# A change to a kernel

A Trainium2 kernel in raw Bass. Each change is traced through the code before it is run; then its result is given, and at the end why.

## The inputs

From the reference program:

~~~python
D_MODEL = 1024
BATCH = 1
SEQ = 512
DEPTH = 2
N_HEADS = 16
N_KV_GROUPS = 2
HEADS_PER_GROUP = N_HEADS // N_KV_GROUPS
HEAD_DIM = 64
N_KV_PARTS = 6
N_BRANCH = 3
L_CMP = 32
STRIDE_CMP = 16
L_SLC = 64
N_SEL = 16
WINDOW = 512
Q_CHUNK = 64
CONV_WIDTH = 31
FFN_HIDDEN = -(-(8 * D_MODEL) // (3 * 256)) * 256
EPS = 1e-6
NEG = -1e30
FORCE = 1e9
CHUNK = 64
N_MEM = 256
A_GROUPS = 4
A_GROUP_DIM = 128
A_WIDTH = A_GROUPS * A_GROUP_DIM
A_BLOCK = 128
FOX_HEADS = 8
FOX_HEAD_DIM = 64
FOX_WIDTH = FOX_HEADS * FOX_HEAD_DIM
Q_BLOCK = 128
POOL_WINDOWS = (2, 4, 8, 16)
POOL_GROUP_DIM = 128
POOL_WIDTH = len(POOL_WINDOWS) * POOL_GROUP_DIM
CONV_WIDTH_2 = 512
CONV_K = 3
MIX_WIDTH = 1024
EVEN_IN = 2 * A_WIDTH + 3 * FOX_WIDTH + FOX_HEADS
ODD_IN = POOL_WIDTH + 3 * CONV_WIDTH_2
XA_HEADS = 4
XA_HEAD_DIM = 128
XA_WIDTH = XA_HEADS * XA_HEAD_DIM
D_FF = -(-(8 * D_MODEL) // (3 * 256)) * 256
N_EVEN = (DEPTH + 1) // 2
N_ODD = DEPTH // 2
_drawn_inputs = setup_inputs
def setup_inputs(seed=0):
    out = dict(first_inputs(seed))
    for name, value in second_inputs(seed + 1).items():
        if name != "x":
            out[name + "_2"] = value
    return out
def setup_inputs(seed=0):
    import zlib
    import numpy as np
    out = dict(_drawn_inputs(seed))
    spreads = {}
    factors = {'a_ln_b': 2.719,
     'cmp_pos_k': 8.0,
     'b_norm': 3.994,
     'g_xa_2': 8.0,
     'g_mem_2': 5.565,
     'xa_gq_2': 8.0,
     'xa_gk_2': 8.0,
     'e_g_qn_2': 6.368,
     'e_g_kn_2': 5.733,
     'o_s_pool_2': 3.029}
    for name, (base, spread) in spreads.items():
        noise = np.random.default_rng([zlib.crc32(name.encode()), seed]).standard_normal(out[name].shape)
        drawn = base * np.exp(spread * noise) if base else spread * noise
        out[name] = __import__('jax').numpy.asarray(drawn.astype(out[name].dtype))
    for name, factor in factors.items():
        out[name] = (out[name] * factor).astype(out[name].dtype)
    return out
~~~

## The kernel

This version passes the check below. Parts that the changes do not touch are left out, as marked.

~~~python
from contextlib import ExitStack
import numpy as np
import concourse.bass as bass
from concourse import mybir
F32 = mybir.dt.float32
FR = mybir.dt.float32r
ALU = mybir.AluOpType
ACT = mybir.ActivationFunctionType
AXX = mybir.AxisListType.X
P = 128
S = 512
NT = S // P
D = 1024
KD = D // P
F = 2816
KF = F // P
HALF = 64
HEADS = 16
FOX = 8
XAH = 4
MEM = 256
TAPS = 31
NCMP = 31
LCMP = 32
STRIDE = 16
EPS = 1e-6
NEG = -1e30
BIG = 3e38
# ... lines 29 to 33 left out
RING_BANKS = 4
# ... lines 35 to 49 left out
    def __init__(self, sem):
        self.sem, self.total = sem, 0
    def reserve(self, n):
        base = self.total
        self.total += n
        return base
def after(eng, signal, value):
    if isinstance(value, int) and value <= 0:
        return
    eng.wait_ge(signal.sem, value)
# ... lines 60 to 70 left out
        self.at = 16512
# ... lines 72 to 84 left out
        self.ssq = self.place("ssq", [P, S])
        self.square_at = self.at
        self.square = self.place("square", [P, 2, S])
        self.pre = self.place("pre", [P, 2, S])
        self.up_at = self.at
        self.up = self.place("up", [P, 2, S])
        self.cols = self.place("cols", [P, NCOLS + KD])
        self.sq = {n: self.place(n, [P, P]) for n in SQUARES}
        self.small = self.place("small", [P, 256])
        self.eps = self.place("eps", [P, 1])
        self.arena0 = self.at
        self.at += ARENA * 1024
        self.psum = ctx.enter_context(nc.psum_tensor("psum", [P, 8, S], F32))
# ... lines 98 to 101 left out
        self.banks_freed = self.flag("banks_freed")
# ... lines 103 to 106 left out
    def place(self, name, shape, dtype=F32, offset=None):
# ... lines 108 to 113 left out
        return self.nc.alloc_sbuf_tensor_at(name, shape, dtype, offset=offset)
    def arena(self, name, kib, shape, dtype=F32):
        return self.place(name, shape, dtype, offset=int(self.arena0 + kib * 1024))
    def flag(self, name):
        if name not in self.flags:
            self.flags[name] = Signal(self.ctx.enter_context(self.nc.semaphore(name)))
        return self.flags[name]
    def col(self, name, i=0):
        return self.cols[:, bass.ds(AT[name] + i, 1)]
# ... lines 123 to 159 left out
    def gpsimd(self, pool):
        pass
    def scalar(self, act):
        pass
    def vector(self, dve):
        pass
    def tensor(self, pe):
        pass
# ... lines 168 to 180 left out
    def gpsimd(self, pool):
        c = self.c
        pool.memset(c.eps[:], EPS).then_inc(self.eps_set.sem, 1)
        for k, n in enumerate(SQUARES):
            pool.dma_start(c.sq[n][:], c.dram["squares"][k]).then_inc(c.consts.sem, 16)
    def scalar(self, act):
        act.sem_inc(self.c.weights_high.sem, SLOTS)
        act.wait_ge(self.cols_in.sem, 16)
        act.wait_ge(self.eps_set.sem, 1)
# ... lines 190 to 194 left out
        fn, mix, both = (slice(AT[n], AT[n] + KD) for n in ("final_norm", "g_mix", "fn_mix"))
        dve.tensor_tensor(cols[:, both], cols[:, fn], cols[:, mix], ALU.mult).then_inc(self.gains_merged.sem, 1)
    def tensor(self, pe):
        pe.sem_inc(self.c.panels_used.sem, SLOTS)
class FirstPanels(Stage):
    def __init__(self, c):
        self.c = c
    def scalar(self, act):
        for n in range(SLOTS, 2 * SLOTS):
            self.c.split_high(act, n, 1, n)
        act.wait_ge(self.c.consts.sem, 16 * len(SQUARES))
    def vector(self, dve):
        for n in range(SLOTS, 2 * SLOTS):
            self.c.split_low(dve, n, 1, n)
        dve.wait_ge(self.c.consts.sem, 16 * len(SQUARES))
    def tensor(self, pe):
        pe.wait_ge(self.c.consts.sem, 16 * len(SQUARES))
class Prepare(Stage):
    def __init__(self, c, gain, norm=None):
        self.c, self.gain, self.norm = c, gain, norm
        self.high, self.ready = c.flag("x_high"), c.flag("x_ready")
        self.high0, self.ready0 = self.high.reserve(KD), self.ready.reserve(KD)
# ... lines 217 to 263 left out
    def __init__(self, c, source, now=False):
        self.c, self.source, self.now, self.step = c, source, now, 0
        c.last_norm = self
        self.stat, self.root, self.done = c.flag("stat"), c.flag("root_s"), c.flag("rstd_s")
# ... lines 268 to 292 left out
    def tensor(self, pe):
        if self.now:
            self.sums(pe)
            self.along(pe)
    def scalar(self, act):
        c = self.c
        act.wait_ge(self.stat.sem, self.stat0 + 1)
        after(act, self.done, self.done0)
        c.nc.scalar.activation(c.root_tok[:], c.psum[:, 5, 0:NT], ACT.Sqrt, bias=c.eps[:]).then_inc(self.root.sem, 1)
# ... lines 302 to 313 left out
        self.stat, self.root, self.done = c.flag("stat"), c.flag("root_s"), c.flag("rstd_s")
        self.spread = c.flag("rstd_spread")
        self.stat0, self.root0, self.first = self.stat.reserve(1), self.root.reserve(2), self.done.reserve(6)
        self.done0 = self.first + 4
        self.spread0 = self.spread.reserve(1)
        self.scaled = c.flag("x_scaled")
# ... lines 320 to 336 left out
        for bank, r in ((self.BANK, self.one), (4, c.rstd_tok)):
# ... lines 338 to 367 left out
    def __init__(self, c, weights, pairs, source, norm, hidden=None, conv=None):
        self.c, self.weights, self.pairs, self.source, self.norm = c, weights, pairs, source, norm
        self.hidden, self.conv, self.taps = hidden, conv, None
        self.panel0, self.product0 = c.take_panels(2 * pairs), c.take_products(2 * pairs)
        self.gated = c.flag("gated")
        self.made = c.flag("made")
        self.high = c.flag("hidden_high")
        self.ready = c.flag("hidden_ready")
# ... lines 376 to 463 left out
    def __init__(self, c, weights, act_parts, source, cuts, pack, gain, bias=None, last=False, weighted=False):
        self.c, self.weights, self.parts, self.source = c, weights, act_parts, source
        self.weighted = weighted
        self.cuts, self.pack, self.gain, self.bias, self.last = cuts, pack, gain, bias, last
        self.norm = c.last_norm
        self.per = KD * len(cuts) // pack
        self.panel0, self.product0 = c.take_panels(self.per), c.take_products(KD)
# ... lines 471 to 475 left out
        self.high, self.ready = c.flag("x_high"), c.flag("x_ready")
# ... lines 477 to 497 left out
        repeat(sp, self.turns, turn, straight=self.last)
# ... lines 499 to 523 left out
        repeat(pe, self.turns, turn, straight=self.last)
# ... lines 525 to 552 left out
        repeat(pool, self.turns, turn, straight=self.weighted)
# ... lines 554 to 571 left out
        repeat(act, self.turns, turn, straight=self.last or self.weighted)
# ... lines 573 to 597 left out
        repeat(dve, self.turns, turn, straight=self.last)
class Store(Stage):
    def __init__(self, c, source):
        self.c, self.source = c, source
        self.out_done = c.flag("out_done")
# ... lines 603 to 609 left out
    def __init__(self, eng, signal):
        self.eng, self.flag = eng, signal
    def link(self, ins):
        ins.then_inc(self.flag.sem, 1)
        self.flag.total += 1
        self.eng.wait_ge(self.flag.sem, self.flag.total)
class Convolution(Stage):
    PAIRS, SHARED, WHOLE = ((0, 1), (2, 3), (4, 5)), (4, 5), (6, 7)
# ... lines 618 to 623 left out
        self.parts = (c.arena("conv_high", 34, [P, KD, S], FR), c.arena("conv_low", 50, [P, KD, S], FR))
        self.diag = c.arena("tap_diagonals", 34, [P, 2 * self.SLOTS_OF_TAPS, P], FR)
        self.wide = (c.arena("conv_in_high", 66, [P, 4, PAD + S], FR),
                     c.arena("conv_in_low", 75, [P, 4, PAD + S], FR))
        self.sq = c.arena("conv_square", 66, [P, 4, S])
# ... lines 629 to 642 left out
        self.high, self.ready = c.flag("conv_high_s"), c.flag("conv_ready")
        self.ready0 = 0
# ... lines 645 to 652 left out
        for _ in range(count):
# ... lines 654 to 671 left out
        c, first = self.c, AT["dw_w"] + 4 * TAPS
        act.activation(self.w_high[:], c.cols[:, first:first + 4 * TAPS], ACT.Copy).then_inc(self.w_rounded.sem, 1)
    def split_taps_low(self, dve):
        c, first = self.c, AT["dw_w"] + 4 * TAPS
# ... lines 676 to 688 left out
        for _ in range(count):
# ... lines 690 to 787 left out
    def __init__(self, c, buffer, width, signal):
        self.buffer, self.width, self.done = buffer, width, c.flag(signal)
    def gpsimd(self, pool):
        pool.memset(self.buffer[:, :, 0:self.width], 0.0).then_inc(self.done.sem, 1)
class Project(Stage):
    def __init__(self, c, weights, count, parts, source, norm, dest, scale=None, func=None, pad=0, first=0):
        self.c, self.weights, self.count, self.parts, self.source = c, weights, count, parts, source
        self.norm, self.dest, self.scale, self.func, self.pad, self.first = norm, dest, scale, func, pad, first
        self.panel0, self.product0 = c.take_panels(count), c.take_products(count)
# ... lines 797 to 853 left out
    def __init__(self, c, weights, parts, source, dest, tiles_=NT, norm=None, func=None):
        self.c, self.weights, self.parts, self.source = c, weights, parts, source
        self.dest, self.tiles, self.norm, self.func = dest, tiles_, norm, func
        self.panel0, self.product0 = c.take_panels(4), c.take_products(4)
# ... lines 858 to 907 left out
    def __init__(self, sums):
        self.sums = sums
    def scalar(self, act):
        self.sums.square_all(act)
# ... lines 912 to 914 left out
        self.c, self.tiles, self.heads, self.width, self.held_until = c, tiles, heads, width, wait
# ... lines 916 to 918 left out
        self.squares, self.stat = c.flag("hn_square"), c.flag("hn_stat")
        self.root, self.done = c.flag("hn_root"), c.flag("hn_inverse")
        self.s0, self.t0 = self.squares.reserve(n), self.stat.reserve(n)
        self.r0, self.d0 = self.root.reserve(1), self.done.reserve(1)
# ... lines 923 to 938 left out
    def scalar(self, act):
        c = self.c
        act.wait_ge(self.stat.sem, self.t0 + len(self.tiles))
        act.activation(self.r[:], c.psum[:, 7, 0:len(self.tiles) * self.nt * self.heads], ACT.Sqrt,
                       bias=c.eps[:]).then_inc(self.root.sem, 1)
    def vector(self, dve):
        dve.wait_ge(self.root.sem, self.r0 + 1)
        dve.reciprocal(self.r[:], self.r[:]).then_inc(self.done.sem, 1)
# ... lines 947 to 949 left out
        self.spread, self.done = c.flag("hn_spread"), c.flag("hn_done")
        self.wide = c.flag("hn_wide")
# ... lines 952 to 983 left out
    def __init__(self, c, source, count, parts, first, waits):
        self.c, self.from_, self.count, self.parts, self.first, self.waits = c, source, count, parts, first, waits
        self.turned, self.high = c.flag("o_turned"), c.flag("o_high")
        self.ready = c.flag("o_ready")
        self.t0, self.h0, self.r0 = self.turned.reserve(count), self.high.reserve(count), self.ready.reserve(count)
# ... lines 989 to 1010 left out
class KeysValues(Stage):
# ... lines 1012 to 1014 left out
        self.panel0, self.product0 = c.take_panels(self.PARTS), c.take_products(self.PARTS)
        c.take_products(2)
        self.parts = (c.arena("xb_high", 0, [P, KD, S], FR), c.arena("xb_low", 16, [P, KD, S], FR))
        self.cmp = c.arena("kv_cmp", 56, [P, 2, S])
        self.keys = c.arena("keys", 60, [P, 4, S])
        self.values = c.arena("values", 68, [P, 2, NT, P])
# ... lines 1021 to 1063 left out
    def low(self, dve, m):
# ... lines 1065 to 1069 left out
    def vector(self, dve):
        c = self.c
        dve.wait_ge(self.norm.done.sem, self.norm.done0 + 2)
        for j in range(self.PARTS):
# ... lines 1074 to 1077 left out
            elif j % 2 == 0:
                b = j // 2 - 1
                dve.tensor_tensor(self.keys[0:64, 2 * b, :], bank[0:64], c.rstd[0:64, :], ALU.mult).then_inc(
# ... lines 1081 to 1089 left out
        dve.sem_inc(c.banks_freed.sem, 2)
        self.low(dve, 6)
        self.low(dve, 7)
    def gpsimd(self, pool):
        c = self.c
        for b in range(2):
            pool.wait_ge(self.written.sem, b + 1)
            pool.wait_ge(c.banks_freed.sem, self.product0 + 3 + 2 * b)
            pool.dma_start(self.keys[64:128, 2 * b, :], self.keys[0:64, 2 * b, :]).then_inc(self.key_copies.sem, 16)
            pool.dma_start(self.keys[0:64, 2 * b + 1, :], self.keys[64:128, 2 * b + 1, :]).then_inc(
                self.key_copies.sem, 16)
class CompressBlocks(Stage):
    def __init__(self, comp):
        self.comp = comp
    def gpsimd(self, pool):
        self.comp.load(pool)
    def vector(self, dve):
        self.comp.blocks(dve)
class Compress(Stage):
    def __init__(self, c, kv):
        self.c, self.kv = c, kv
        self.w1 = c.arena("phi_w1", 32, [P, 2, LCMP * HALF])
        self.blk = c.arena("cmp_blocks", 48, [P, 2, LCMP, 32])
# ... lines 1113 to 1120 stand in the diff
    def load(self, pool):
        c = self.c
        pool.wait_ge(c.banks_freed.sem, self.kv.source.product0 + KD)
        for t, n in ((self.w1, "phi_w1"), (self.pos, "cmp_pos"), (self.w2, "phi_w2")):
            pool.dma_start(t[:], c.dram[n]).then_inc(self.loaded.sem, 16)
        pool.wait_ge(self.blocked.sem, 4)
        pool.memset(self.kc[:], 0.0).then_inc(self.cleared.sem, 1)
        pool.memset(self.vc[:], 0.0).then_inc(self.cleared.sem, 1)
    def blocks(self, dve):
        c = self.c
        dve.wait_ge(self.loaded.sem, 48)
        dve.wait_ge(c.banks_freed.sem, self.kv.product0 + 2)
        for j in range(2):
            v = self.kv.cmp[:, j, :].rearrange("p (n l) -> p l n", l=STRIDE)
            for h in range(2):
                dve.tensor_tensor(self.blk[:, j, h * STRIDE:(h + 1) * STRIDE, 0:NCMP], v[:, :, h:h + NCMP],
                                  self.pos[:, j, h * STRIDE:(h + 1) * STRIDE].rearrange(
                                      "p (l a) -> p l a", a=1).to_broadcast([P, STRIDE, NCMP]),
                                  ALU.add).then_inc(self.blocked.sem, 1)
    def vector(self, dve):
        c = self.c
# ... lines 1142 to 1148 stand in the diff
                q = slice(32 * h, 32 * h + NCMP)
                dve.tensor_copy(self.vc[q, g, h * HALF:(h + 1) * HALF],
                                c.psum[q, 7 - 3 * g, h * HALF:(h + 1) * HALF]).then_inc(self.kept.sem, 1)
    def scalar(self, act):
        act.wait_ge(self.hidden.sem, 1)
        act.activation(self.hid[:, :, 0:NCMP], self.c.psum[:, 4, 0:64].rearrange("p (a n) -> p a n", a=2)[:, :, 0:NCMP],
                       ACT.Silu).then_inc(self.silued.sem, 1)
    def tensor(self, pe):
        c = self.c
        halves = [slice(0, 64), slice(64, 128)]
        for j in range(2):
            pe.wait_ge(self.blocked.sem, 2 * j + 2)
            for l in range(LCMP):
                for q in halves:
                    mm = pe.matmul(c.psum[q, 4, j * 32:j * 32 + NCMP], self.w1[q, j, l * HALF:(l + 1) * HALF],
                                   self.blk[q, j, l, 0:NCMP], start=(l == 0), stop=(l == LCMP - 1),
                                   skip_group_check=True)
        mm.then_inc(self.hidden.sem, 1)
        pe.wait_ge(self.silued.sem, 1)
        pe.wait_ge(self.gates.kept.sem, 1)
# ... lines 1169 to 1174 left out
        for g, q in enumerate(halves):
            for h in range(4):
                mm = pe.matmul(c.psum[32 * h:32 * h + NCMP, 7 - 3 * g, h * HALF:(h + 1) * HALF],
                               self.hid[q, 1, 0:NCMP], self.w2[q, 1, :], start=True, stop=True,
                               skip_group_check=True)
        mm.then_inc(self.mapped.sem, 1)
class Gates(Stage):
    N = 3 * HEADS
    def __init__(self, c, source, norm):
# ... lines 1184 to 1191 left out
    def tensor(self, pe):
# ... lines 1193 to 1206 left out
        mm.then_inc(self.turned.sem, 1)
    def scalar(self, act):
        c = self.c
        c.ahead(c.split_high, act, self.panel0, 0, 0, 1)
        act.wait_ge(c.banks_freed.sem, self.product0 + 1)
        act.activation(c.pre[0:self.N, 0, :], c.pre[0:self.N, 0, :], ACT.Sigmoid).then_inc(self.done.sem, 1)
    def vector(self, dve):
# ... lines 1214 to 1216 left out
        dve.tensor_tensor(c.pre[n, 0, :], c.psum[n, self.product0 % RING_BANKS, :], c.rstd[n, :],
                          ALU.mult).then_inc(c.banks_freed.sem, 1)
        dve.wait_ge(c.banks_freed.sem, self.product0 + 1)
        dve.sem_inc(c.banks_freed.sem, 3)
        c.ahead(c.split_low, dve, self.panel0, 0, 0, 1)
        dve.wait_ge(self.turned.sem, 1)
        dve.tensor_copy(self.gates[:], c.psum[:, 5, 0:256].rearrange("p (i n) -> p i n", i=NT)[:, :, 0:self.N]
                        ).then_inc(self.kept.sem, 1)
# ... lines 1225 to 1240 stand in the diff
        pool.wait_ge(self.comp.hidden.sem, 1)
# ... lines 1242 to 1337 stand in the diff
            yield h, slice(64 * h, 64 * h + 64), slice(64 - 64 * h, 128 - 64 * h)
    def scalar(self, act):
        act.wait_ge(self.c.banks_freed.sem, self.project.product0 + KD)
        for h, own, _ in self.rows():
            act.activation(self.twice[h][own], self.q[own], ACT.Copy).then_inc(self.high_done.sem, 1)
    def vector(self, dve):
        for h, own, _ in self.rows():
            dve.wait_ge(self.high_done.sem, h + 1)
            dve.tensor_tensor(self.low[own], self.q[own], self.twice[h][own].bitcast(F32), ALU.subtract).then_inc(
                self.low_done.sem, 1)
    def gpsimd(self, pool):
        for h, own, other in self.rows():
# ... lines 1350 to 1365 stand in the diff
    def vector(self, dve):
        for k in range(4):
            keys = self.kv.keys[:, k, :]
            dve.wait_ge(self.high.sem, k + 1)
            dve.tensor_tensor(self.odd[0:64, k, :], keys[0:64], self.odd[0:64, k, :].bitcast(F32),
# ... lines 1371 to 1376 stand in the diff
    LAG = 4
    def __init__(self, c, name, kind, q, tiles_, where, **more):
        self.c, self.kind, self.q, self.tiles, self.more = c, kind, q, tiles_, more
        self.branches = 2 if kind == "sparse" else 1
        self.units = [(h, b, i) for h in range(2) for b in range(self.branches) for i in range(NT)]
        self.U = len(self.units)
        a = where
        self.scores_sb = [c.arena(f"{name}_sc{k}", a[0] + 2 * k, [P, S]) for k in range(self.RING)]
# ... lines 1385 to 1404 left out
    def v(self, signal, it, u):
        return self.b0[signal] + u + 1 + self.U * it
# ... lines 1407 to 1413 left out
    def small(self, k, u):
        return self.c.small[:, 16 * k + u % self.U:16 * k + u % self.U + 1]
    def tensor(self, pe):
        c, U, ring = self.c, self.U, self.RING
        sparse = self.kind == "sparse"
        self.more["wait_tensor"](pe)
        def body(it, groups, steps, first):
            for s in steps:
# ... lines 1422 to 1433 left out
                if u < U and (u >= 0 or not first):
                    h, b, i = self.units[u % U]
                    pair = it * P - (P if u < 0 else 0)
# ... lines 1437 to 1575 left out
    def __init__(self, c, items, wait, signal):
        self.c, self.items, self.held_until = c, items, wait
        self.done = c.flag(signal)
        self.d0 = self.done.total
        self.done.reserve(16 * len(items))
    def value(self):
        return self.d0 + 16 * len(self.items)
    def gpsimd(self, pool):
        self.held_until(pool)
        for dst, src in self.items:
            pool.dma_start(dst, src).then_inc(self.done.sem, 16)
# ... lines 1587 to 1623 left out
    def gpsimd(self, pool):
        pool.wait_ge(self.us.norm.stat.sem, self.us.norm.stat0 + 1)
        pool.wait_ge(self.loads.done.sem, self.loads.value())
        pool.memset(self.w[64:128, :, 0:64], 0.0).then_inc(self.masked.sem, 1)
    def scalar(self, act):
        c = self.c
        for g in range(4):
            act.wait_ge(self.made.sem, g + 1)
            act.activation(self.parts[0][:, g, :], c.up[:, g % 2, :], ACT.Copy).then_inc(self.high.sem, 1)
# ... lines 1633 to 1717 left out
    def __init__(self, c, lf):
        self.c, self.lf = c, lf
# ... lines 1720 to 1751 left out
    def gpsimd(self, pool):
        pool.memset(self.t[0][:, 0:self.W], 0.0).then_inc(self.pads.sem, 1)
        pool.memset(self.t[1][:, 0:self.W], 0.0).then_inc(self.pads.sem, 1)
# ... lines 1755 to 1774 left out
    def __init__(self, c, hgg, project, pads):
        self.c, self.hgg, self.project, self.pads = c, hgg, project, pads
        self.xg = c.arena("pool_xg", 65, [P, 4, 2 + S])
        self.chain = c.flag("vector_chain")
    def gpsimd(self, pool):
        pool.memset(self.xg[:, :, 0:2], 0.0).then_inc(self.pads.sem, 1)
# ... lines 1781 to 1833 left out
    def __init__(self, mem):
        self.mem = mem
    def gpsimd(self, pool):
        self.mem.load(pool)
# ... lines 1838 to 1889 left out
    def __init__(self, c, weights, mem, dest):
        self.c, self.weights, self.mem, self.dest = c, weights, mem, dest
        self.panel0, self.product0 = c.take_panels(4), c.take_products(4)
# ... lines 1893 to 1910 left out
    def scalar(self, act):
        for j in range(4):
            self.c.ahead(self.c.split_high, act, self.panel0, j, 0, 4)
# ... lines 1914 to 1920 left out
class MemoryAttention(Stage):
    SCALE = 1.0 / float(np.sqrt(P))
# ... lines 1923 to 2011 left out
    def low(self, dve, h):
# ... lines 2013 to 2016 left out
class From:
    def __init__(self, ready, ready0):
        self.ready, self.ready0 = ready, ready0
def plan(c):
    stages = []
    def add(stage):
        stages.append(stage)
        return stage
# ... lines 2025 to 2028 left out
    def memory_attention(layer, free, w_out, mixer_parts, source):
        mem = Memory(c, layer, free, source)
        add(MemoryLoad(mem))
        res = add(Residual(c, w_out, mixer_parts, source, [KD], 1, ("g_xa", KD * layer)))
# ... lines 2033 to 2038 left out
        keys = add(MemoryKeys(c, f"xa_wk{layer}", mem, mk))
# ... lines 2040 to 2043 left out
        rows = [c.pre[:, 0, :], c.pre[:, 1, :], c.up[:, 0, :], c.up[:, 1, :]]
        qsum = HeadSums(c, f"xq_rms{layer}", [q[:, h, :] for h in range(XAH)], 1, S, queries, rows)
        rows = [c.square[:, k // 2, k % 2 * MEM:(k % 2 + 1) * MEM] for k in range(XAH)]
# ... lines 2047 to 2055 left out
        def normed(eng):
            eng.wait_ge(hn.done.sem, hn.d0 + XAH)
            eng.wait_ge(c.banks_freed.sem, keys.product0 + XAH + RING_BANKS)
        att = add(MemoryAttention(c, layer, q, mk, mv, parts, normed))
        res = add(Residual(c, f"xa_wo{layer}", parts, att, [XAH], 2, ("g_ffn", KD * layer)))
# ... lines 2061 to 2071 left out
    res = add(Residual(c, "pw2", conv.parts, conv, [KD], 1, ("ffn_norm", 0), bias="pw2_b"))
    norm = add(Norm(c, res))
    res = feed_forward("ffn_in0", "ffn_out0", res, norm, ("kv_norm", 0))
    norm = add(Norm(c, res))
    kv = add(KeysValues(c, res, norm))
    comp = Compress(c, kv)
    add(CompressBlocks(comp))
    q = c.arena("queries", 72, [P, KD, S])
    qp = add(Project(c, "w_q", KD, kv.parts, kv, norm, q, scale=0.125))
# ... lines 2081 to 2111 stand in the diff
    parts = (c.arena("ey_high", 0, [P, KD, S], FR), c.arena("ey_low", 16, [P, KD, S], FR))
    u, v = c.arena("u", 32, [P, 4, S]), c.arena("v", 40, [P, NT, 512])
    ws, gv, bs = c.arena("w_s", 48, [P, 4, P]), c.arena("g_v", 50, [P, 512]), c.arena("b_s", 52, [P, 4, P])
    qk, vv = c.arena("fox_qk", 54, [P, 8, S]), c.arena("fox_v", 70, [P, NT, 512])
    tri = c.arena("tri", 84, [P, S])
    bf, mask = c.place("b_f", [P, FOX]), c.place("mask", [P, P])
    hidden_read = res.product0 + KD
# ... lines 2119 to 2138 left out
    rows = [c.pre[:, 0, :], c.pre[:, 1, :], c.up[:, 0, :], c.up[:, 1, :], c.square[:, 0, :], c.square[:, 1, :],
# ... lines 2140 to 2155 left out
    att = add(CausalAttention(c, "fox", "fox", qk[:, 0:4, :], 4, (borrowed + 8, borrowed + 16, (78, 80, 82, 84)), keys=qk[:, 4:8, :], values=vv,
# ... lines 2157 to 2159 left out
    split = add(Split(c, o, 4, parts, 4, lambda pe: pe.wait_ge(att.added.sem, fox_done)))
    res, norm = memory_attention(0, lambda pool: pool.wait_ge(att.added.sem, fox_done), "e_w_out", parts,
                                 From(split.ready, split.r0 - 4))
    res = feed_forward("ffn2_in0", "ffn2_out0", res, norm, ("g_mix", KD))
# ... lines 2164 to 2213 left out
def rows(w, per=2):
    k, n = w.shape
    return w.reshape(k // P // per, per, P, n).transpose(0, 2, 1, 3).reshape(k // P // per, P, per * n)
# ... lines 2217 to 2297 left out
def kernel(**inputs):
# ... lines 2299 to 2302 left out
    dram = {n: nc.dram_tensor(n, a.shape, mybir.dt.from_np(a.dtype), kind="ExternalInput").ap()
            for n, a in arrays.items()}
    dram["out"] = nc.dram_tensor("out", [KD, P, S], F32, kind="ExternalOutput").ap()
# ... lines 2306 to 2308 left out
~~~

## The check

Each version is built for the chip and then run in the instruction-level simulator with its race detector on. The run must end, and the outputs must be finite and agree with the reference within bounds. A version can fail by a data race, a semaphore race, a deadlock, NaN or inf, wrong values, a read of memory that it has not written, or a refusal by the build. The simulator fills memory that was never written with NaN and refuses most reads of bytes that still belong to an earlier tile.

## Change 1, to the kernel above

~~~diff
--- before.py
+++ after.py
@@ -1113,8 +1113,8 @@
         self.pos = c.place("cmp_pos", [P, 2, LCMP])
         self.w2 = c.place("phi_w2", [P, 2, HALF])
         self.vc = c.arena("cmp_values", 56, [P, 2, 4 * HALF])
-        self.kc = c.arena("cmp_keys", 58, [P, 2, 32])
-        self.hid = c.arena("cmp_hidden", 58.25, [P, 2, 32])
+        self.kc = c.arena("cmp_keys", 58, [P, 2, 64])
+        self.hid = c.arena("cmp_hidden", 58.5, [P, 2, 32])
         self.loaded, self.cleared = c.flag("phi_loaded"), c.flag("cmp_cleared")
         self.blocked, self.hidden, self.silued = c.flag("blocked"), c.flag("phi_hidden"), c.flag("phi_silu")
         self.mapped, self.kept = c.flag("phi_mapped"), c.flag("cmp_kept")
@@ -1142,7 +1142,9 @@
         dve.wait_ge(self.cleared.sem, 2)
         dve.wait_ge(self.mapped.sem, 1)
         for g in range(2):
-            dve.tensor_copy(self.kc[:, g, 0:NCMP], c.psum[:, 6 - g, 0:NCMP]).then_inc(self.kept.sem, 1)
+            for h in range(2):
+                q = slice(64 * h, 64 * h + 64)
+                dve.tensor_copy(self.kc[q, g, 32 * h:32 * h + NCMP], c.psum[q, 6 - g, 0:NCMP]).then_inc(self.kept.sem, 1)
         dve.wait_ge(self.mapped.sem, 2)
         for g in range(2):
             for h in range(4):
@@ -1225,16 +1227,13 @@
 class CompressedAttention(Stage):
     def __init__(self, c, q, kv, comp, gates, project):
         self.c, self.q, self.kv, self.comp, self.gates, self.project = c, q, kv, comp, gates, project
-        self.bias = c.arena("cmp_bias", 48, [P, NT, HEADS, 32])
-        self.o = c.arena("o", 32, [P, NT, D])
-        self.t = c.arena("cmp_scores", 0, [P, 2, 256])
-        self.prob = c.arena("cmp_probs", 8, [P, 4, 256])
-        self.pt = c.arena("cmp_probs_turned", 4, [P, 2, 256])
-        self.m = c.arena("cmp_small", 6, [P, 8, 32])
-        names = ("cs_loaded", "cs_scores", "cs_scored", "cs_exp", "cs_prob", "cs_turned", "cs_copied", "cs_out",
-                 "cs_kept")
-        (self.loaded, self.scores, self.scored, self.exped, self.probs, self.turned, self.copied, self.out,
-         self.kept) = [c.flag(n) for n in names]
+        self.bias = c.arena("cmp_bias", 38, [P, NT, HEADS, 32])
+        self.t = c.arena("cmp_scores", 48, [P, 2, NT, 8 * 32])
+        self.m = c.arena("cmp_small", 8, [P, 8, 32])
+        self.pt = c.arena("cmp_probs_turned", 30, [P, 4, S])
+        self.loaded, self.scores, self.added = c.flag("cs_loaded"), c.flag("cs_scores"), c.flag("cs_added")
+        self.scored, self.exped, self.probs = c.flag("cs_scored"), c.flag("cs_exp"), c.flag("cs_prob")
+        self.turned, self.copied = c.flag("cs_turned"), c.flag("cs_copied")
         self.chain = c.flag("vector_chain")
     def gpsimd(self, pool):
         c = self.c
@@ -1242,96 +1241,73 @@
         pool.dma_start(self.bias[:], c.dram["cmp_bias"]).then_inc(self.loaded.sem, 16)
     def tensor(self, pe):
         c = self.c
-        pe.wait_ge(self.comp.kept.sem, 10)
+        pe.wait_ge(self.comp.kept.sem, 12)
         pe.wait_ge(self.gates.turned.sem, 1)
         pe.wait_ge(self.gates.kept.sem, 1)
-        pe.wait_ge(c.banks_freed.sem, self.project.product0 + KD)
-        for s in range(8 + 3):
-            if s < 8:
-                g, i = divmod(s, NT)
-                after(pe, self.scored, s - 1)
-                for h in range(8):
-                    half = slice(64 * (h % 2), 64 * (h % 2) + 64)
-                    mm = pe.matmul(c.psum[:, 4 + h % 2 + 2 * (s % 2), h * 32:(h + 1) * 32],
-                                   self.q[half, 4 * g + h // 2, i * P:(i + 1) * P], self.comp.kc[half, g, :],
-                                   start=True, stop=True, skip_group_check=True)
-                mm.then_inc(self.scores.sem, 1)
-            u = s - 2
-            if 0 <= u < 8:
-                pe.wait_ge(self.probs.sem, u + 1)
-                after(pe, self.copied, u - 1)
-                for a in range(2):
-                    mm = pe.transpose(c.psum[:, 2 * (u % 2), a * P:(a + 1) * P], self.prob[:, u % 4, a * P:(a + 1) * P],
-                                      c.sq["ident"][:])
-                mm.then_inc(self.turned.sem, 1)
-            u = s - 3
-            if u >= 0:
-                pe.wait_ge(self.copied.sem, u + 1)
-                after(pe, self.kept, u - 1)
-                for a in range(2):
-                    mm = pe.matmul(c.psum[:, 1 + 2 * (u % 2), a * 256:(a + 1) * 256],
-                                   self.pt[:, u % 2, a * P:(a + 1) * P], self.comp.vc[:, u // NT, :], start=True,
-                                   stop=True, skip_group_check=True)
-                mm.then_inc(self.out.sem, 1)
+        pe.wait_ge(c.banks_freed.sem, self.gates.product0 + RING_BANKS)
+        for g in range(2):
+            for i in range(NT):
+                for h in range(4):
+                    at = 256 * (i % 2) + 64 * h
+                    mm = pe.matmul(c.psum[:, 2 * g + i // 2, at:at + 64], self.q[:, 4 * g + h, i * P:(i + 1) * P],
+                                   self.comp.kc[:, g, :], start=True, stop=True, skip_group_check=True)
+            mm.then_inc(self.scores.sem, 1)
+    def turn(self, pe, g):
+        c = self.c
+        pe.wait_ge(self.probs.sem, g + 1)
+        for a in range(2):
+            for i in range(NT):
+                mm = pe.transpose(c.psum[:, 4 + 2 * g + a, i * P:(i + 1) * P], self.t[:, g, i, a * P:(a + 1) * P],
+                                  c.sq["ident"][:])
+            mm.then_inc(self.turned.sem, 1)
     def scalar(self, act):
         act.preload_act_table(ACT.Exp)
-        for s in range(8 + 2):
-            if s < 8:
-                act.wait_ge(self.scored.sem, s + 1)
-                after(act, self.turned, s - 3)
-                act.activation(self.prob[:, s % 4, :], self.t[:, s % 2, :], ACT.Exp).then_inc(self.exped.sem, 1)
-            u = s - 2
-            if u >= 0:
-                act.wait_ge(self.turned.sem, u + 1)
-                after(act, self.out, u - 1)
-                act.activation(self.pt[:, u % 2, :], self.c.psum[:, 2 * (u % 2), 0:256], ACT.Copy).then_inc(
-                    self.copied.sem, 1)
+        for g in range(2):
+            act.wait_ge(self.scored.sem, g + 1)
+            act.activation(self.t[:, g], self.t[:, g], ACT.Exp).then_inc(self.exped.sem, 1)
+        for k in range(4):
+            act.wait_ge(self.turned.sem, k + 1)
+            act.activation(self.pt[:, k, :], self.c.psum[:, 4 + k, :], ACT.Copy).then_inc(self.copied.sem, 1)
     def vector(self, dve):
         self.ch = Chain(dve, self.chain)
         dve.wait_ge(self.loaded.sem, 16)
         dve.wait_ge(self.gates.kept.sem, 1)
-        for s in range(8 + 4):
-            if s < 8:
-                self.score(dve, s)
-            if 0 <= s - 1 < 8:
-                self.share(dve, s - 1)
-            u = s - 4
-            if u >= 0:
-                dve.wait_ge(self.out.sem, u + 1)
-                g, i = divmod(u, NT)
-                dve.tensor_copy(self.o[:, i, g * 512:(g + 1) * 512], self.c.psum[:, 1 + 2 * (u % 2), :]).then_inc(
-                    self.kept.sem, 1)
-    def heads(self, buffer):
-        return buffer.rearrange("p (h n) -> p h n", h=8)
-    def row(self, k, u):
-        return self.m[:, 4 * (u % 2) + k, 0:8]
-    def wide(self, k, u):
-        return self.row(k, u).rearrange("p (h a) -> p h a", a=1).to_broadcast([P, 8, 32])
-    def score(self, dve, u):
-        c, (g, i), t = self.c, divmod(u, NT), self.heads(self.t[:, u % 2, :])
-        dve.wait_ge(self.scores.sem, u + 1)
-        after(dve, self.exped, u - 1)
-        for a in range(2):
-            s = c.psum[:, 4 + a + 2 * (u % 2), 0:256].rearrange("p (h n) -> p h n", h=8)[:, a:8:2, :]
-            self.ch.link(dve.tensor_tensor(t[:, a:8:2, :], s, self.bias[:, i, 8 * g + a:8 * g + 8:2, :], ALU.add))
-        self.ch.link(dve.tensor_reduce(self.row(0, u), t, AXX, ALU.max))
-        dve.tensor_tensor(t, t, self.wide(0, u), ALU.subtract).then_inc(self.scored.sem, 1)
-    def share(self, dve, u):
-        c, (g, i), p = self.c, divmod(u, NT), self.heads(self.prob[:, u % 4, :])
-        dve.wait_ge(self.exped.sem, u + 1)
-        self.ch.link(dve.tensor_reduce(self.row(1, u), p, AXX, ALU.add))
-        self.ch.link(dve.reciprocal(self.row(2, u), self.row(1, u)))
-        self.ch.link(dve.tensor_tensor(self.row(3, u), self.row(2, u), self.gates.gates[:, i, 8 * g:8 * g + 8],
+        for g in range(2):
+            self.score(dve, g)
+        for g in range(2):
+            self.share(dve, g)
+    def rows(self, g):
+        return self.t[:, g].rearrange("p i (h n) -> p (i h) n", h=8)
+    def small(self, k, g):
+        return self.m[:, 4 * g + k, :]
+    def wide(self, k, g):
+        return self.small(k, g).rearrange("p (h a) -> p h a", a=1).to_broadcast([P, 32, 32])
+    def score(self, dve, g):
+        c = self.c
+        dve.wait_ge(self.scores.sem, g + 1)
+        self.ch.link(dve.tensor_tensor(self.t[:, g], c.psum[:, 2 * g:2 * g + 2, :].rearrange(
+            "p b (i n) -> p (b i) n", i=2), self.bias[:, :, 8 * g:8 * g + 8, :].rearrange("p i h n -> p i (h n)"),
+            ALU.add))
+        dve.sem_inc(self.added.sem, 1)
+        self.ch.link(dve.tensor_reduce(self.small(0, g), self.rows(g), AXX, ALU.max))
+        dve.tensor_tensor(self.rows(g), self.rows(g), self.wide(0, g), ALU.subtract).then_inc(self.scored.sem, 1)
+    def share(self, dve, g):
+        c = self.c
+        dve.wait_ge(self.exped.sem, g + 1)
+        self.ch.link(dve.tensor_reduce(self.small(1, g), self.rows(g), AXX, ALU.add))
+        self.ch.link(dve.reciprocal(self.small(2, g), self.small(1, g)))
+        self.ch.link(dve.tensor_tensor(self.small(3, g).rearrange("p (i h) -> p i h", i=NT),
+                                       self.small(2, g).rearrange("p (i h) -> p i h", i=NT),
+                                       self.gates.gates[:, :, 8 * g:8 * g + 8], ALU.mult))
+        self.ch.link(dve.tensor_scalar(self.small(3, g)[:, 0:8], self.small(3, g)[:, 0:8], c.col("seen"), None,
                                        ALU.mult))
-        if i == 0:
-            self.ch.link(dve.tensor_scalar(self.row(3, u), self.row(3, u), c.col("seen"), None, ALU.mult))
-        dve.tensor_tensor(p, p, self.wide(3, u), ALU.mult).then_inc(self.probs.sem, 1)
+        dve.tensor_tensor(self.rows(g), self.rows(g), self.wide(3, g), ALU.mult).then_inc(self.probs.sem, 1)
 class StackQueries(Stage):
     def __init__(self, c, q, project):
         self.c, self.q, self.project = c, q, project
         self.twice = (c.place("queries_even", [P, KD, S], FR, offset=c.xh_at),
                       c.place("queries_odd", [P, KD, S], FR, offset=c.xl_at))
-        self.low = c.arena("queries_low", 12, [P, KD, S])
+        self.low = c.arena("queries_low", 12, [P, KD, S], FR)
         self.high_done, self.low_done, self.copied = c.flag("q_high"), c.flag("q_low"), c.flag("q_copied")
     def rows(self):
         for h in range(2):
@@ -1350,16 +1326,17 @@
             pool.wait_ge(self.high_done.sem, h + 1)
             pool.dma_start(self.twice[h][other], self.twice[h][own]).then_inc(self.copied.sem, 16)
 class StackKeys(Stage):
-    def __init__(self, c, kv, after_stage):
-        self.c, self.kv, self.after = c, kv, after_stage
+    def __init__(self, c, kv, gates):
+        self.c, self.kv, self.gates = c, kv, gates
         self.even = c.arena("keys_even", 60, [P, 4, S], FR)
-        self.odd = c.arena("keys_odd", 48, [P, 4, S], FR)
+        self.odd = c.arena("keys_odd", 0, [P, 4, S], FR)
         self.high, self.done = c.flag("k_high"), c.flag("k_stacked")
     def scalar(self, act):
         act.wait_ge(self.kv.key_copies.sem, 64)
-        act.wait_ge(self.after.kept.sem, 8)
+        act.wait_ge(self.gates.turned.sem, 1)
         for k in range(4):
             act.activation(self.odd[:, k, :], self.kv.keys[:, k, :], ACT.Copy).then_inc(self.high.sem, 1)
+    def evens(self, act):
         for k in range(4):
             act.wait_ge(self.done.sem, 2 * k + 1)
             act.activation(self.even[0:64, k, :], self.kv.keys[0:64, k, :], ACT.Copy).then_inc(self.high.sem, 1)
@@ -1371,6 +1348,188 @@
                               ALU.subtract).then_inc(self.done.sem, 1)
             dve.tensor_tensor(self.even[64:128, k, :], keys[64:128], self.odd[64:128, k, :].bitcast(F32),
                               ALU.subtract).then_inc(self.done.sem, 1)
+class EvenKeys(Stage):
+    def __init__(self, keys):
+        self.keys = keys
+    def scalar(self, act):
+        self.keys.evens(act)
+class BranchAttention(Stage):
+    ROUNDS, SETS, TURNED, RING, BIASES = 4 * KD, 4, 2, 8, 3
+    ORDER = (3, 2, 1, 0)
+    TURN_LAG, OUT_LAG = 2, 3
+    def __init__(self, c, stacked, keys, kv, comp, cmp_att, gates, distance, dist):
+        self.c, self.stacked, self.keys, self.kv, self.comp = c, stacked, keys, kv, comp
+        self.cmp, self.gates, self.distance, self.dist = cmp_att, gates, distance, dist
+        wide = [c.place("probs_a", [P, 1024], offset=c.square_at), c.place("probs_b", [P, 1024], offset=c.up_at),
+                c.arena("probs_c", 48, [P, 1024]), c.arena("probs_d", 52, [P, 1024])]
+        second = [c.arena(f"probs_second{k}", 8 + k, [P, 256]) for k in range(self.SETS)]
+        self.p = [(w[:, 896:1024], s[:], w[:, 512:896], w[:, 0:512]) for w, s in zip(wide, second)]
+        turned = [c.arena(f"probs_turned{k}", 38 + 5 * k, [P, 1280]) for k in range(self.TURNED)]
+        self.pt = [(t[:, 0:512], t[:, 512:896], t[:, 896:1152], t[:, 1152:1280]) for t in turned]
+        self.biases = (c.pre[:, 0, :], c.pre[:, 1, :], c.ssq[:])
+        self.parts = (c.arena("o_high", 72, [P, KD, S], FR), stacked.low)
+        r = self.ROUNDS
+        names = (("at_staged", HEADS), ("at_scores", 4 * r), ("at_scored", 4 * r), ("at_probs", 4 * r),
+                 ("at_coef", 2 * r), ("at_fox", 4 * r), ("at_turned", 4 * r), ("at_copied", 3 * r), ("at_added", r),
+                 ("at_out", r), ("o_high", KD), ("o_ready", KD))
+        (self.biased, self.scores, self.scored, self.probs, self.coef, self.scaled, self.turned, self.copied,
+         self.first, self.out, self.high, self.ready) = [c.flag(n) for n, _ in names]
+        assert all(c.flag(n).reserve(count) == 0 for n, count in names)
+        self.ready0 = 0
+    def head(self, n):
+        return 2 * (n // 4) + n % 2
+    def branch(self, n):
+        return n % 4 // 2
+    def scored_at(self, n, i):
+        return 4 * n + self.ORDER.index(i) + 1
+    def score_bank(self, n, i):
+        c = self.c
+        return (c.psum[:, 1, 384:512], c.psum[:, 2, 256 * (n % 2):256 * (n % 2) + 256], c.psum[:, 1, 0:384],
+                c.psum[:, 0, :])[i]
+    def turn_bank(self, n, t):
+        c = self.c
+        return (c.psum[:, 3, :], c.psum[:, 4, 0:384], c.psum[:, 5, 256 * (n % 2):256 * (n % 2) + 256],
+                c.psum[:, 4, 384:512])[t]
+    def stat(self, k, n):
+        at = 32 * k + 4 * (n % self.RING)
+        return self.c.small[:, at:at + 4]
+    def gpsimd(self, pool):
+        c = self.c
+        pool.wait_ge(self.dist.done.sem, self.dist.value())
+        for k in range(self.BIASES):
+            self.slope(pool, k)
+        for n in range(self.ROUNDS):
+            if n >= 2 and self.head(n) != self.head(n - 1) and n % 4 >= 2 and self.head(n) + self.BIASES < HEADS:
+                self.slope(pool, self.head(n) + self.BIASES)
+            for i in self.ORDER:
+                p = self.p[n % self.SETS][i]
+                pool.wait_ge(self.coef.sem, 2 * n + 2)
+                pool.tensor_scalar(p, p, self.stat(3, n)[:, i:i + 1], None, ALU.mult).then_inc(self.scaled.sem, 1)
+    def slope(self, pool, head):
+        if head >= self.BIASES:
+            last = 4 * ((head - self.BIASES) // 2) + 2 + (head - self.BIASES) % 2
+            pool.wait_ge(self.scored.sem, 4 * last + 4)
+        pool.tensor_scalar(self.biases[head % self.BIASES], self.distance[:], self.c.col("slopes", head), None,
+                           ALU.mult).then_inc(self.biased.sem, 1)
+    def tensor(self, pe):
+        pe.wait_ge(self.stacked.copied.sem, 32)
+        pe.wait_ge(self.stacked.low_done.sem, 2)
+        pe.wait_ge(self.keys.high.sem, 8)
+        pe.wait_ge(self.keys.done.sem, 8)
+        pe.wait_ge(self.kv.copied.sem, 2)
+        pe.wait_ge(self.cmp.added.sem, 2)
+        for s in range(self.ROUNDS + self.OUT_LAG):
+            if s < self.ROUNDS:
+                self.score(pe, s)
+            if s < 2:
+                self.cmp.turn(pe, s)
+            if 0 <= s - self.TURN_LAG < self.ROUNDS:
+                self.turn(pe, s - self.TURN_LAG)
+            if 0 <= s - self.OUT_LAG:
+                self.weigh(pe, s - self.OUT_LAG)
+    def score(self, pe, n):
+        c, h, b, pair = self.c, n % 2, self.branch(n), n // 4
+        g, own = pair // 4, slice(64 * h, 64 * h + 64)
+        keys = (self.keys.even, self.keys.odd)[h][:, 2 * b + g, :]
+        for i in self.ORDER:
+            out, t, width = self.score_bank(n, i), slice(i * P, (i + 1) * P), (i + 1) * P
+            if n >= 1:
+                pe.wait_ge(self.scored.sem, self.scored_at(n - 1, i))
+            pe.matmul(out, self.stacked.twice[h][:, pair, t], keys[:, 0:width], start=True, stop=False,
+                      skip_group_check=True)
+            pe.matmul(out, self.stacked.low[own, pair, t], keys[own, 0:width], start=False, stop=True,
+                      skip_group_check=True).then_inc(self.scores.sem, 1)
+    def turn(self, pe, n):
+        c = self.c
+        if n == 0:
+            pe.wait_ge(self.cmp.copied.sem, 4)
+        for t in range(NT):
+            out = self.turn_bank(n, t)
+            if t == 0:
+                pe.wait_ge(self.scaled.sem, 4 * n + 4)
+                after(pe, self.first, n)
+            else:
+                after(pe, self.copied, 3 * (n - 1) + t)
+            for i in range(t, NT):
+                mm = pe.transpose(out[:, (i - t) * P:(i - t + 1) * P], self.p[n % self.SETS][i][:, t * P:(t + 1) * P],
+                                  c.sq["ident"][:])
+            mm.then_inc(self.turned.sem, 1)
+    def weigh(self, pe, n):
+        c, h, b, pair = self.c, n % 2, self.branch(n), n // 4
+        g, own = pair // 4, slice(64 * h, 64 * h + 64)
+        acc = c.psum[:, 6 + pair % 2, :]
+        if n % 4 == 0:
+            after(pe, self.ready, pair - 1)
+            at = slice(P * (pair % 2), P * (pair % 2) + P)
+            pe.matmul(acc, self.comp.vc[:, g, at], self.cmp.pt[:, pair // 2, :], start=True, stop=False,
+                      skip_group_check=True)
+        for t in range(NT):
+            if t == 0:
+                pe.wait_ge(self.first.sem, n + 1)
+            else:
+                pe.wait_ge(self.copied.sem, 3 * n + t)
+            mm = pe.matmul(acc[own, t * P:S], self.kv.values[:, b, t, 64 * g:64 * g + 64], self.pt[n % self.TURNED][t],
+                           start=False, stop=(n % 4 >= 2 and t == NT - 1), skip_group_check=True)
+        mm.then_inc(self.out.sem, 1)
+    def scalar(self, act):
+        act.preload_act_table(ACT.Exp)
+        for s in range(self.ROUNDS + self.TURN_LAG):
+            if s < self.ROUNDS:
+                for i in self.ORDER:
+                    p = self.p[s % self.SETS][i]
+                    act.wait_ge(self.scored.sem, self.scored_at(s, i))
+                    act.activation(p, p, ACT.Exp, bias=self.stat(0, s)[:, i:i + 1], scale=-1.0,
+                                   accum_out=self.stat(1, s)[:, i:i + 1]).then_inc(self.probs.sem, 1)
+            n = s - self.TURN_LAG
+            if n >= 0:
+                for t in range(1, NT):
+                    act.wait_ge(self.turned.sem, 4 * n + t + 1)
+                    after(act, self.out, n - self.TURNED + 1)
+                    act.activation(self.pt[n % self.TURNED][t], self.turn_bank(n, t), ACT.Copy).then_inc(
+                        self.copied.sem, 1)
+            n = s - self.OUT_LAG
+            if n >= 0 and n % 4 == 3:
+                self.keep_high(act, n // 4)
+        self.keep_high(act, KD - 1)
+    def keep_high(self, act, pair):
+        act.wait_ge(self.out.sem, 4 * pair + 4)
+        act.activation(self.parts[0][:, pair, :], self.c.psum[:, 6 + pair % 2, :], ACT.Copy).then_inc(self.high.sem, 1)
+    def vector(self, dve):
+        c = self.c
+        for s in range(self.ROUNDS + self.OUT_LAG):
+            if s < self.ROUNDS:
+                self.bias_and_max(dve, s)
+            if 0 <= s - 1 < self.ROUNDS:
+                n = s - 1
+                dve.wait_ge(self.probs.sem, 4 * n + 4)
+                dve.reciprocal(self.stat(2, n), self.stat(1, n)).then_inc(self.coef.sem, 1)
+                dve.wait_ge(self.coef.sem, 2 * n + 1)
+                column = (self.branch(n) + 1) * HEADS + self.head(n)
+                dve.tensor_tensor(self.stat(3, n), self.stat(2, n), self.gates.gates[:, :, column], ALU.mult).then_inc(
+                    self.coef.sem, 1)
+            n = s - self.TURN_LAG
+            if 0 <= n < self.ROUNDS:
+                dve.wait_ge(self.turned.sem, 4 * n + 1)
+                after(dve, self.out, n - self.TURNED + 1)
+                dve.tensor_copy(self.pt[n % self.TURNED][0], self.turn_bank(n, 0)).then_inc(self.first.sem, 1)
+            n = s - self.OUT_LAG
+            if n >= 0 and n % 4 == 3:
+                pair = n // 4
+                dve.wait_ge(self.high.sem, pair + 1)
+                dve.tensor_tensor(self.parts[1][:, pair, :], c.psum[:, 6 + pair % 2, :],
+                                  self.parts[0][:, pair, :].bitcast(F32), ALU.subtract).then_inc(self.ready.sem, 1)
+    def bias_and_max(self, dve, n):
+        head = self.head(n)
+        for i in self.ORDER:
+            width = (i + 1) * P
+            if n % 4 < 2:
+                dve.wait_ge(self.biased.sem, head + 1)
+            after(dve, self.turned, 4 * (n - self.SETS) + 4)
+            dve.wait_ge(self.scores.sem, 4 * n + self.ORDER.index(i) + 1)
+            dve.tensor_copy(self.stat(4, n)[:, i:i + 1], self.c.eps[:])
+            dve.tensor_tensor_reduce(self.p[n % self.SETS][i], self.score_bank(n, i),
+                                     self.biases[head % self.BIASES][:, S - width:S], -1.0, BIG, ALU.add, ALU.min,
+                                     self.stat(0, n)[:, i:i + 1]).then_inc(self.scored.sem, 1)
 class CausalAttention(Stage):
     RING, PROBS = 4, 8
     SCORE_BANKS, TURN_BANKS = (4, 5, 6, 3), (7, 0)
@@ -2081,31 +2240,17 @@
     gates = add(Gates(c, kv, norm))
     stacked = add(StackQueries(c, q, qp))
     comp.gates = gates
+    keys = add(StackKeys(c, kv, gates))
     add(comp)
+    add(EvenKeys(keys))
     cmp_att = add(CompressedAttention(c, q, kv, comp, gates, qp))
     distance = c.arena("distance", 28, [P, S])
     def gates_done(pool):
         pool.wait_ge(gates.turned.sem, 1)
     dist = add(Loads(c, [(distance[:], c.dram["distance"])], gates_done, "distance_in"))
-    def wait_tensor(pe):
-        pe.wait_ge(cmp_att.kept.sem, 8)
-        pe.wait_ge(keys.high.sem, 8)
-        pe.wait_ge(keys.done.sem, 8)
-        pe.wait_ge(kv.copied.sem, 2)
-    def wait_scalar(act):
-        act.wait_ge(dist.done.sem, dist.value())
-        act.wait_ge(stacked.copied.sem, 32)
-        act.wait_ge(stacked.low_done.sem, 2)
-        act.wait_ge(cmp_att.kept.sem, 8)
-    keys = add(StackKeys(c, kv, cmp_att))
-    att = add(CausalAttention(c, "sparse", "sparse", stacked.low, KD, (0, 72, (8, 10, 30, 56)), keys=(keys.even, keys.odd),
-                              twice=stacked.twice, values=kv.values,
-                              distance=distance, gates=gates.gates, out=cmp_att.o, wait_tensor=wait_tensor,
-                              wait_scalar=wait_scalar, wait_vector=lambda dve: None))
-    done = att.v(att.added, KD - 1, att.U - 1)
-    parts = (c.arena("o_high", 0, [P, KD, S], FR), c.arena("o_low", 16, [P, KD, S], FR))
-    split = add(Split(c, cmp_att.o, KD, parts, 0, lambda pe: pe.wait_ge(att.added.sem, done)))
-    res = add(Residual(c, "w_o", parts, From(split.ready, split.r0), [KD], 1, ("ffn_norm", KD)))
+    att = add(BranchAttention(c, stacked, keys, kv, comp, cmp_att, gates, distance, dist))
+    parts = att.parts
+    res = add(Residual(c, "w_o", parts, From(att.ready, att.ready0), [KD], 1, ("ffn_norm", KD)))
     norm = add(Norm(c, res))
     res = start = feed_forward("ffn_in1", "ffn_out1", res, norm, ("fn_mix", 0), weighted=True)
     norm = add(DoubleNorm(c, res))
~~~

### Trace

1. Hunks in order.
- Compress layout: `kc` grows to [P,2,64] at 58 KiB, `hid` moves to 58.5.
- Compress.vector: four half-partition copies into `kc`, so `kept` totals 12.
- CompressedAttention: `bias` at 38, `t` at 48, `m` at 8, `pt` at 30, new flag `added`; scores in banks 0-3, transposes in banks 4-7.
- StackQueries: `low` becomes FR.
- StackKeys: `odd` moves to 0 and waits on `gates.turned`; `evens` becomes the stage EvenKeys.
- BranchAttention: new stage on four engines, banks 0-7, `c.small`, `pre`, `ssq`, `square`, `up`, arena 8-12, 38-56, 72-88.
- plan: new order; the old sparse attention and Split go, with `wait_tensor` and `wait_scalar`.

2. `kc` and `kept`. `kc` takes 2×64×4 = 512 bytes, 58 to 58.5; `hid` runs 58.5 to 58.75, below `keys` at 60. Copies number 4 + 8 = 12, matching `pe.wait_ge(self.comp.kept.sem, 12)`. The memset of `kc[:]` precedes them through `cleared >= 2`. The result is block diagonal, so column 64h+32·parity of `psum[:, 2g + i//2]` matches `(h n)` with eight heads.

3. `keys_odd` at 0-8 overlays `xb_high`. PE reads that in Project and Gates, then raises `gates.turned` on a later matmul. The Trainium skill, "TensorE: Matmul & The Clock Gate", states that matmuls start and end in program order, so `act.wait_ge(self.gates.turned.sem, 1)` covers those reads.

4. Compressed buffers. `bias` (38-46) overlays `phi_w1` (32-48); the DMA follows `pool.wait_ge(self.comp.hidden.sem, 1)`, raised after the last `w1` read. `t` (48-56) overlays `blk`, last read by PE before `hidden`; DVE writes `t` after `scores >= 1`, which is later on PE. `pt` (30-38) overlays `xb_low` and `w1`, and is written after `turned`. The `after` waits of the old loop on `scored`, `copied`, `out` guarded ring reuse that no longer exists: g = 0 and g = 1 use separate banks and halves of `t`.

5. Removed wait `banks_freed >= project.product0 + KD` before PE reads `q`. The replacement `gates.product0 + RING_BANKS` belongs to Gates, built after `qp`, so it is a higher count of the same semaphore and includes the `sem_inc(c.banks_freed.sem, 3)`. Banks 0-3 are free and `q` is written at that value.

6. Banks 4-7 for `cmp.turn`. Compress copies out of them finished at `kept >= 12`. ACT copies bank 4+k at `turned >= k+1`, and `turn(pe, 0)` waits `cmp.copied >= 4` before reusing 3-5; `weigh(0)` on bank 6 comes later on PE. Can it deadlock? `cmp.probs` comes from `share`, which precedes all BranchAttention work on DVE and needs only `exped`. No cycle forms.

7. Bank 1 holds both `score_bank(n,0)` (384:512) and `score_bank(n,2)` (0:384). Does PE write one while DVE reads the other? Order is 3, 2, 1, 0. For n = 0, PE writes i=2 (scores 2), i=1 (scores 3), then i=0 into bank 1. The only waits in that loop are `if n >= 1: pe.wait_ge(self.scored.sem, self.scored_at(n - 1, i))`. DVE reads `psum[:, 1, 0:384]` once `scores >= 2`, and nothing holds PE's i=0 write until `scored >= 2`. For n = 1, i=2 waits `scored >= 2`, while DVE's read of `psum[:, 1, 384:512]` is the one raising `scored` to 4; again unordered. For n = 31, i=0 waits 124, while this round's i=2 read raises 126. The Trainium skill, "PSUM — Partial Sum Buffer", states that two engines on one bank and quadrant collide even on disjoint columns. All accesses span 128 partitions. This is a bank conflict in every round.

8. Bank 4 holds `turn_bank(n,1)` (0:384) and `turn_bank(n,3)` (384:512). For n = 0, ACT copies t=1 at `turned >= 2`; PE's t=3 waits `after(pe, self.copied, 3*(n-1)+3)` = 0, so no wait. For n = 5 it waits 15, the previous round only, while this round's t=1 copy raises 16. Same conflict, ACT against PE.

9. Banks 2 and 5 alternate halves. Score (n,1) waits `scored_at(n-1,1)`, and turn t=2 waits `copied >= 3(n-1)+2`, so the other half's read is complete. These two are ordered.

10. The added `dve.tensor_copy(self.stat(4, n)[:, i:i + 1], self.c.eps[:])` writes `small` columns 128-159, read by no printed line of the stage. The same column is rewritten at n+8 on the same engine, after many waits on `coef`, `probs` and `scores`. It follows a reduce with an accumulator output and precedes one writing `stat(0,n)`, columns 0-31, with no shared bytes. Its operands are legal SBUF fp32 [P,1].

11. `p` sets. Set 2 is at 48-52 over `t[:, 0]` and set 3 over `t[:, 1]`. DVE writes them at n = 2, 3 after `scores >= 9`, which PE raises after `cmp.turn(0)` (s=0) and `cmp.turn(1)` (s=1). For n = 4 the wait `turned >= 4` frees set 0. `second` (8-12) overlays `m` (8-9): `second[0]` is written at n=0, i=1, after `scores >= 3`. The last read of `m` is the final multiply of `share(1)`, which raises `probs` to 2; PE waits for that only at s=1. Engine order on DVE and several intervening instructions separate them, but no semaphore does, so this is a possible further report.

12. `pt` at 38-48 overlays `bias`; first written after `turned >= 1`, downstream of `cmp.added >= 2`. Reuse at n = 2 waits `out >= 1`.

13. Slopes. Pool issues heads 0-2, then at n=2 head 3 (waits `scored >= 12`), at n=3 head 4 (waits 16), and so on to head 15 at n=26. DVE round 5 needs `biased >= 4`, issued at Pool's n=2. Pool's round 2 scaling follows `scored >= 12`, which needs PE score 2 only. No cycle; total 16 = HEADS.

14. Epilogue. ACT runs s to 33, so pairs 0-6 are kept in the loop (s = 6..30) and pair 7 after it. `parts[1]` overwrites `low[:, pair]` after `high >= pair+1`, itself after `out >= 4·pair+4`, later than that pair's scores. `o_high` overlays `q`, whose reads finished by `low_done >= 2` and the compressed scores. Banks 6/7: DVE reads after ACT through `high`; PE reuses after `ready >= pair-1`.

15. Legality. With `low` as FR both operands of the second score matmul are FR; DVE writes FR `even` in the same form. The assert on `o_high`/`o_ready`/`at_*` reserves holds if no earlier stage reserves them; Split and the fox attention are built later, and the earlier lines are left out. `accum_out` accumulator start state: the Trainium skill does not say.

16. Weighing. The bank 1 sharing of step 7 is unordered from round 0 onward and is met first; bank 4 (step 8) follows at s = 2. The `m`/`second[0]` overlap of step 11 is possible and of the same class. A build refusal of a new operand or the assert cannot be shown from printed lines. If the detector tracked bytes only, steps 7 and 8 would go unreported. The forecast is a data race, as a PSUM bank conflict between PE's score write and DVE's reduce on bank 1.

Verdict before the run: it fails with a data race (chance of passing: 25 in 100).

### Result

The version failed with a data race.

~~~text
PsumBankConflict: PSUM bank conflict (core 0): DVE READ(psum) and the earlier PE WRITE(psum) both use PSUM bank 1, partitions 0-31, and nothing orders them: the earlier instruction is PE instruction #3051 and engine DVE is only synchronized with PE instructions through #3048.
Prior Instruction I-11786 :  PE Matmult out=[dt.float32@psum_set+896:[[4096, 128], [1, 128]]] in=[dt.float32r@keys_even_101_set:[[2048, 128], [1, 128]], dt.float32r@queries_even_98_set:[[4096, 128], [1, 128]]] start_tensor_calc=True stop_tensor_calc=False tile_size=(128, 128) tile_position=(0, 0) 
Current Instruction I-6570 : DVE TENSOR_TENSOR_REDUCE_ADD_MIN out=[dt.float32@probs_a_108_set+512:[[1024, 128], [1, 384]], dt.float32@small_68_set+2:[[256, 128], [1, 1]]] in=[dt.float32@psum_set+512:[[4096, 128], [1, 384]], dt.float32@pre_60_set+128:[[1024, 128], [1, 384]], 300000000000000000000000000000000000000, -1] isa_opcode=174 verify=True op_name=TENSOR_TENSOR_REDUCE_ADD_MIN rd1_en=True subdim=0 shape=CustomDveShape.TTSS imm2=0.0 row=1 perf_max=0 stateful=False 
~~~

## Trying a fix

Step 7 found this: `psum_set+896` is bank 1, column 384, the i=0 score; `psum_set+512` with 384 columns is the i=2 score that DVE reduces. PE #3048 ends i=2, #3051 begins i=0. The edits order both directions there, and likewise in bank 4, which step 8 named.

~~~diff
--- before.py
+++ after.py
@@ -1434,6 +1434,8 @@
         for i in self.ORDER:
             out, t, width = self.score_bank(n, i), slice(i * P, (i + 1) * P), (i + 1) * P
-            if n >= 1:
-                pe.wait_ge(self.scored.sem, self.scored_at(n - 1, i))
+            if i == 0:
+                pe.wait_ge(self.scored.sem, self.scored_at(n, 2))
+            elif n >= 1:
+                pe.wait_ge(self.scored.sem, self.scored_at(n - 1, 0 if i == 2 else i))
             pe.matmul(out, self.stacked.twice[h][:, pair, t], keys[:, 0:width], start=True, stop=False,
                       skip_group_check=True)
@@ -1450,5 +1452,5 @@
                 after(pe, self.first, n)
             else:
-                after(pe, self.copied, 3 * (n - 1) + t)
+                after(pe, self.copied, (3 * n, 3 * n - 1, 3 * n + 1)[t - 1])
             for i in range(t, NT):
                 mm = pe.transpose(out[:, (i - t) * P:(i - t + 1) * P], self.p[n % self.SETS][i][:, t * P:(t + 1) * P],
~~~

PE now writes i=0 after `scored` 4n+2 and i=2 after 4n; in bank 4, t=3 follows `copied` 3n+1 and t=1 follows 3n. Each counted DVE or ACT step needs only PE work issued earlier, so no cycle forms. Banks 2 and 5 were already ordered. Hidden risks are the `m` and `second[0]` overlap on DVE, buffers in left-out later stages, and numerics. A pass is more likely than not. Chance of passing: 77 in 100.

The patched version failed with a data race.

~~~text
RaceCondition: Single-core race (core 0)
WRITE(probs_second0_112) without proper synchronization with prior op READ(cmp_small_105) which is DVE instruction #520, but this WRITE is only synchronized with DVE instructions through #519.
Prior Instruction I-6562 : DVE TensorTensor wait:S[vector_chain]>=12 out=[dt.float32@cmp_scores_104_set+1024:[[2048, 128], [1, 1024]]] in=[dt.float32@cmp_scores_104_set+1024:[[2048, 128], [1, 1024]], dt.float32@cmp_small_105_set+224:[[256, 128], [1, 32], [0, 32]]] op=AluOpType.mult  update:S[cs_prob]++1
[cut]
~~~

### A second try, on top of the first

The bank conflict is gone, and a fault that it hid shows, the overlap of step 11. The change puts `m` at 8 KiB and `second[0]`, `probs_second0`, over the same 1 KiB. DVE #520, the last multiply of `share(1)`, reads `small(3, 1)`, columns 224 to 255 of `m`, and raises `cs_prob`. DVE then writes `second[0]` in round 0 at i = 1. Its waits on `biased` and `scores` lead back at most to `cs_added`, which precedes #520; the last `vector_chain` wait covers DVE only through #519. The message is cut after the prior instruction, so the writer follows from the code. The repair needs a wait on `cs_prob` reaching 2 before the branch rounds. Placed after the `share` loop it covers every later DVE write; moving `m` would need arena space not shown free.

~~~diff
--- before.py
+++ after.py
@@ -1277,4 +1277,5 @@
         for g in range(2):
             self.share(dve, g)
+        dve.wait_ge(self.probs.sem, 2)
     def rows(self, g):
         return self.t[:, g].rearrange("p i (h n) -> p (i h) n", h=8)
~~~

Both increments of `cs_prob` come from DVE instructions already issued, and they need only `scores` and the exponentials on ACT, so the wait ends and closes the read of #520. The later DVE rewrites in the printed stage follow waits on `coef`, `turned` or `out`. What remains is the part of the run not yet reached: buffers such as `square`, `up` and `ssq` passing to left-out stages, and the values themselves. Chance of passing: 77 in 100.

The patched version passed the check.

The patched version passed, so the bank waits and the `cs_prob` wait together suffice; it was not run on a chip. The first try's run no longer reported bank 1 but stopped before the ACT copies of bank 4, whose waits no run tested alone. The patch cures both faults. It gives up the overlap of PE's second write into bank 1 or bank 4 with the read of the first output there.

## Why change 1 failed

The rule for banks 1 and 4 is the one that step 7 takes from the PSUM page: engines are kept apart by bank and quadrant, not by column. Before the change, `SCORE_BANKS` and `TURN_BANKS` of the old sparse attention named separate banks.

The second fault has another rule: in this check, issue order on an engine such as DVE does not show that an earlier read has ended, so a write over its bytes needs a wait that covers the read, or an explicit drain. Before the change, `m` lay at 6 KiB, and `wait_tensor` and `wait_scalar` counted `cmp_att.kept` to 8, which followed the last reads of `m` through `probs` and `out`.

By the PSUM page a chip is harmed when the bank accesses overlap: the run ends with status 1004 and colliding readers mostly get wrong data.

The trace in hindsight. Steps 7 and 11 decided it. The counts 2, 4, 124 and 126 of step 7 hold, and step 11 named the missing semaphore that the first try's run then reported.

The runs settle the doubt of step 16: the detector tracks banks, not only bytes, and the build accepted the FR operands and the assert. Steps 3, 5 and 15 rested partly on left-out lines.

No run shown reported the bank 4 conflict of step 8; the patched version orders it in both directions.

To carry over. When a change packs two matmul or transpose outputs into one PSUM bank, check the waits per bank and quadrant rather than per column range: a write by PE must be ordered, before or after, against another engine's read of the other output in the same bank and quadrant. When it lays a new buffer over an old one, look for a semaphore that covers the last read of the old one, even if the same engine does both.
